# A change to a kernel

A Trainium2 kernel in raw Bass. Each change is traced through the code before it is run; then its result is given, and at the end why.

## The inputs

From the reference program:

~~~python
D_MODEL = 1024
BATCH = 1
SEQ = 256
DEPTH = 2
PLE_DIM = 256
R_HEADS = 4
R_DK = 64
R_DV = 128
R_CHUNK = 128
ROPE_BASE = 10000.0
M_HEADS = 4
M_DK = 64
M_DV = 128
M_CHUNK = 64
M_CONV = 4
AB_MIX = R_HEADS * R_DV + M_HEADS * M_DV
AB_SIZES = (R_HEADS * R_DK, R_HEADS * R_DK, R_HEADS * R_DV, R_HEADS * R_DV,
            M_HEADS * M_DK, M_HEADS * M_DK, M_HEADS * M_DV, M_HEADS * M_DV,
            M_HEADS, M_HEADS)
AB_COLS = sum(AB_SIZES)
N_HEADS = 16
N_KV_GROUPS = 2
HEAD_DIM = 64
CMP_BLOCK = 32
CMP_STRIDE = 16
CMP_HIDDEN = 256
SLC_BLOCK = 64
N_SELECT = 16
WINDOW = 512
Q_BLOCK = 128
NSA_SIZES = (N_HEADS * HEAD_DIM,) + (N_KV_GROUPS * HEAD_DIM,) * 6 + (N_HEADS * 3,)
NSA_COLS = sum(NSA_SIZES)
D_FF = 2816
FFN_CONV = 3
NEG = -1e30
BIG = 1e30
EPS = 1e-6
GRID_W = 64
CTX_LEN = 256
N_EVEN = (DEPTH + 1) // 2
N_ODD = DEPTH // 2
FOURIER_GROUPS = 4
FOURIER_GROUP_DIM = 128
FOURIER_WIDTH = FOURIER_GROUPS * FOURIER_GROUP_DIM
CONV_GROUPS = 4
CONV_WIDTH = 512
def setup_inputs(seed=0):
    out = dict(first_inputs(seed))
    for name, value in second_inputs(seed + 1).items():
        if name != "x":
            out[name + "_2"] = value
    return out
def setup_inputs(seed=0):
    import zlib
    import numpy as np
    out = dict(_drawn_inputs(seed))
    spreads = {}
    factors = {'ab_conv_b': 4.736,
     'ab_ret_norm_g': 5.344,
     'ab_ig_b': 8.0,
     'ab_m_norm_g': 5.768,
     'nsa_norm_g': 7.436,
     'nsa_q_norm_g': 8.0,
     'nsa_k_norm_g': 8.0,
     'nsa_cmp_pos_k': 8.0,
     'nsa_gate_b': 6.603,
     'ffn_norm_g': 2.882,
     'ffn_conv_b': 4.158,
     'ple_norm_g': 4.304,
     'ple_gate_norm_g': 8.0,
     'ctx_2': 13.323,
     'b_mod_2': 5.339,
     'norm_mix_g_2': 7.407,
     'norm_ffn_g_2': 36.559,
     'q_norm_g_2': 64.0,
     'k_norm_g_2': 64.0,
     'sink_logit_2': 8.0,
     'b_router_g_2': 57.612,
     'b_router_e_2': 64.0,
     'nsa_cmp_pos_v': 5.985,
     'c_ctx_2': 2.701}
    for name, (base, spread) in spreads.items():
        noise = np.random.default_rng([zlib.crc32(name.encode()), seed]).standard_normal(out[name].shape)
        drawn = base * np.exp(spread * noise) if base else spread * noise
        out[name] = __import__('jax').numpy.asarray(drawn.astype(out[name].dtype))
    for name, factor in factors.items():
        out[name] = (out[name] * factor).astype(out[name].dtype)
    return out
~~~

## The kernel

This version passes the check below. Parts that the changes do not touch are left out, as marked.

~~~python
from contextlib import ExitStack
import numpy as np
import concourse.bass as bass
from concourse import mybir
F32 = mybir.dt.float32
I32 = mybir.dt.int32
U32 = mybir.dt.uint32
ALU = mybir.AluOpType
ACT = mybir.ActivationFunctionType
AXX = mybir.AxisListType.X
P = 128
D = 1024
T = 256
KC = D // P
# ... lines 15 to 22 left out
RING = 5
PAIRS = NE // 2
NO_TOKEN = 16384
def constant_table():
    entries = []
    def add(name, a):
        a = np.asarray(a, np.float64)
        full = np.zeros((P, a.shape[1]))
        full[:a.shape[0]] = a
        entries.append((name, full))
# ... lines 33 to 81 left out
    def place(name):
        if name in late:
            return late.index(name)
        return len(late) + (0 if name[:4] in ("deca", "head") else 1 if name.startswith("dft") else 2)
    entries.sort(key=lambda e: place(e[0]))
# ... lines 87 to 100 left out
def param_table(x):
    at, cols, o = {}, [], 0
# ... lines 103 to 133 left out
    def step(self, instr, *keys):
        instr.then_inc(self.sem, 1)
        self.n += 1
        for k in keys:
            assert (self.name, k) not in self.table or self.table[self.name, k] == self.n, k
            self.table[self.name, k] = self.n
        return instr
    def settle(self):
        self.eng.wait_ge(self.sem, self.n)
def build_program(nc, a, out, table, PARAM_AT, stop=None):
    ctx = ExitStack()
    with ctx:
        def sb(name, cols, dt=F32):
# ... lines 147 to 149 left out
        X = sb("resid", 4 * D)[:, :].rearrange("p (t d) -> p t d", t=4)
        HTF = sb("normed_t", KC * 512)[:, :]
        HT = HTF.rearrange("p (k t) -> p k t", k=KC)
        XS = sb("scaled", 2 * D)[:, :].rearrange("p (t d) -> p t d", t=2)
        ring = sb("ring", RING * 4096)
        CST = sb("consts", CONST_AT["decay0"][0] + 7760)
        Z = sb("arena", 12288)
        GB = sb("rows_bcast", 2 * D)[:, :].rearrange("p (t d) -> p t d", t=2)
# ... lines 158 to 160 left out
        SM = sb("small", 1024)
        PS = ctx.enter_context(nc.psum_tensor("psum", [P, 8, 512], F32))
        slots = [ring[:, i * 4096:(i + 1) * 4096] for i in range(RING)]
        sems = {n: sem(f"{n}_done") for n in ("pe", "act", "dve", "pool")}
        ring_sem = [sem(f"slot{i}_loaded") for i in range(RING)]
# ... lines 166 to 173 left out
        ident = cst("ident")
        def upto(who, key):
            return table.get((who, key), 1)
# ... lines 177 to 201 left out
        for nm, c0, n in AB_TILES:
# ... lines 203 to 241 left out
        if on("nsa"):
            cols = lambda c0, n: a["nsa_w_in"][0].rearrange("(p k) n -> p k n", k=KC)[:, :, c0:c0 + n]
# ... lines 244 to 272 left out
        owner_of, slot_of, need = {}, {}, {}
        before_moe = {}
        counts, last = [0] * RING, [None] * RING
        for n, (name, parts) in enumerate(stream):
# ... lines 277 to 283 left out
        def W(name):
            return slots[slot_of[name]]
# ... lines 286 to 292 left out
        gates_written = [sem(f"gate_rows{i}_written") for i in range(2)]
        gate_loaded = [sem(f"gate{j}_loaded") for j in range(4)]
        block = ctx.enter_context(nc.Block())
        def freed(eng, tile):
            wait(eng, "dve" if tile.startswith("mod") else "pe", tile + ".used")
# ... lines 298 to 303 stand in the diff
            def __init__(self, eng):
                self.eng = eng
                self.p = Progress("pe", sems["pe"], eng, table)
                self.banks = {}
            def take(self, b, who, key):
                if b in self.banks:
                    wait(self.eng, *self.banks[b])
                self.banks[b] = (who, key)
            def idle_product(self, b, n):
                if b in self.banks:
                    wait(self.eng, *self.banks[b])
                self.eng.matmul(PS[:, b, 0:n], ident, CST[:, 0:n], start=True, stop=True)
            def weights(self, name):
                self.eng.wait_ge(ring_sem[slot_of[name]], need[name])
                return W(name)
# ... lines 319 to 323 left out
        V = Z[:, 2048:3072].rearrange("p (t n) -> p t n", t=2)
        SRG = Z[:, 3072:4096].rearrange("p (t n) -> p t n", t=2)
        MPAD = Z[:, 4096:4096 + 4 * 259].rearrange("p (c t) -> p c t", c=4)
        MQK = Z[:, 5136:6160].rearrange("p (c t) -> p c t", c=4)
        MV = Z[:, 6160:6160 + 1032].rearrange("p (t h e) -> p t h e", t=2, h=4)
        SMO = Z[:, 7200:8224].rearrange("p (t n) -> p t n", t=2)
        RTMP = Z[:, 8224:9248].rearrange("p (j n) -> p j n", j=4)
        PB = Z[:, 9248:9248 + 1536].rearrange("p (b n) -> p b n", b=4)
        EB = Z[:, 10784:10784 + 768].rearrange("p (b n) -> p b n", b=2)
# ... lines 333 to 338 stand in the diff
            return 2 * (t % 2) + hf + (4 if name == "n.mix1" or name == "n.mix0" and t >= 2 else 0)
        def norm_table(ac, p):
            p.step(ac.activation(SM[0:1, 824:825], cst("eps", 1), ACT.Sqrt))
        def norm_act_tile(ac, p, name, t):
            p.step(ac.activation(XS[:, t % 2, :], X[:, t, :], ACT.Square, accum_out=SM[:, 800 + t:801 + t]))
# ... lines 344 to 358 left out
        def norm_dve(dv, p, name, tiles, g, shift=None, scaled=()):
# ... lines 360 to 364 left out
        def norm_columns(dv, p, name, tiles, g, shift=None):
# ... lines 366 to 397 left out
        def rows(te, name, t, bank, reader, n=512, c0=0, src=None, tag=None, last=False, kc=KC, k0=0, within=(-1, None)):
# ... lines 399 to 412 left out
        def ab_pe(te):
# ... lines 414 to 427 left out
            pe.wait_ge(sems["dve"], upto("dve", "ab.if.pad"))
            te.take(2, "act", "ab.f")
            for k in range(KC):
                g = 32 * (k % 4)
                m = pe.matmul(PS[g:g + 32, 2, 0:256], w[:, 8 * k:8 * k + 32], HT[:, k, 0:T], start=(k < 4), stop=(k >= 4))
            p.step(m, "ab.if.done", "ab.if.used")
            for t in range(2):
                pe.wait_ge(sems["dve"], upto("dve", f"ab.rot{t}"))
                te.take(t, "act", f"ab.rt{t}")
                for c in range(4):
                    m = pe.transpose(PS[:, t, P * c:P * c + P], QKR[:, t, P * c:P * c + P], ident)
                p.step(m, f"ab.rtr{t}")
            def group(name, t, bank, reader, steps):
                w = te.weights(name).rearrange("p (k n) -> p k n", k=KC)
                te.take(bank, *reader)
                for k in range(KC):
                    for step in steps.get(k, ()):
# ... lines 445 to 450 stand in the diff
                for j in range(2):
                    m = pe.matmul(PS[0:4, 2, 256 * j:256 * j + 256], cst("gate_sum")[:, 4 * j:4 * j + 4], GPART, start=True, stop=True)
# ... lines 453 to 459 left out
            def ret_scores(h):
                if h == 0:
                    pe.wait_ge(sems["act"], upto("act", "ab.rt1"))
                scores("ret", h, RT, h % 2, ("dve", f"ret.p{h}"))
# ... lines 464 to 470 stand in the diff
                pe.matmul(PS[:, 6, P * g:P * g + P], PB[:, g, 0:P], vv(0), start=True, stop=True)
                pe.matmul(PS[:, 7, P * g:P * g + P], PB[:, g, P:2 * P], vv(0), start=True, stop=False)
                m = pe.matmul(PS[:, 7, P * g:P * g + P], PB[:, g, 2 * P:3 * P], vv(1), start=False, stop=True)
# ... lines 474 to 483 stand in the diff
                    pe.wait_ge(sems["act"], upto("act", "ml.mqk3"))
                    pe.wait_ge(consts_loaded, 16)
                te.take(1, "dve", f"ml.g{h}")
                p.step(pe.matmul(PS[:, 1, 0:256], cst(f"head{h}", 4), G4, start=True, stop=True), f"ml.gb{h}")
                scores("ml", h, MQK, 0, ("dve", f"ml.ps{h}"))
            def ml_values(g):
                pe.wait_ge(sems["dve"], upto("dve", f"ml.p{g}"))
                b0, b1 = ((3, 4), (6, 7))[g // 2]
                if g % 2 == 0:
                    te.take(b0, "dve", f"ml.o0{g // 2}")
                    te.take(b1, "dve", f"ml.o1{g // 2}")
                o = 129 * (g % 2)
                pe.matmul(PS[:, b0, o:o + 129], PB[:, g, 0:P], MV[:, 0, g, :], start=True, stop=True)
                pe.matmul(PS[:, b1, o:o + 129], PB[:, g, P:2 * P], MV[:, 0, g, :], start=True, stop=False)
                m = pe.matmul(PS[:, b1, o:o + 129], PB[:, g, 2 * P:3 * P], MV[:, 1, g, :], start=False, stop=True)
                p.step(m, f"ml.pv{g}")
            def mixed_turn(j, t, b):
                pe.wait_ge(sems["dve"], upto("dve", f"ab.y{j}{t}"))
                te.take(b, "dve", f"ab.yt{j}{t}")
                for c in range(4):
                    m = pe.transpose(PS[:, b, P * c:P * c + P], YTOK[:, t, 512 * j + P * c:512 * j + P * c + P], ident)
                p.step(m, f"ab.ytr{j}{t}")
            def out_half(n, t, b, j, steps):
                w = te.weights(f"ab.out{n}").rearrange("p (k n) -> p k n", k=KC)
                if j == 0:
                    te.take(b, "dve", f"ab.res{n}{t}")
                for k in range(4 * j, 4 * j + 4):
                    for step in steps.get(k, ()):
                        step()
# ... lines 513 to 527 stand in the diff
            pe.wait_ge(sems["dve"], upto("dve", "ab.yt01"))
            out_half(0, 0, 0, 0, {})
            out_half(1, 0, 1, 0, {})
            out_half(0, 1, 5, 0, {})
            out_half(1, 1, 2, 0, {2: [lambda: mixed_turn(1, 0, 3)]})
            mixed_turn(1, 1, 4)
# ... lines 534 to 541 left out
        def ab_act(ac, p):
            for t in range(2):
                norm_act_tile(ac, p, "n.ab", t)
            for c in range(4):
                ac.wait_ge(sems["pe"], upto("pe", f"ab.mqk{c | 1}"))
# ... lines 547 to 549 left out
            p.step(ac.activation(GPART, PS[:, 2, 0:256], ACT.Copy), "ab.parts")
            for t in range(2):
                ac.wait_ge(sems["pe"], upto("pe", f"ab.rtr{t}"))
                p.step(ac.activation(RT[:, :, P * t:P * t + P], PS[:, t, :].rearrange("p (c t) -> p c t", c=4), ACT.Copy),
# ... lines 554 to 557 left out
            p.step(ac.activation(gates4[:, 0:256], PS[0:4, 2, 0:256], ACT.Identity, bias=ig_b), "ab.i")
            p.step(ac.activation(G4, PS[0:4, 2, 256:512], ACT.Identity, bias=fg_b), "ab.f")
            p.settle()
            p.step(ac.activation(gates4[:, 256:512], G4, ACT.Abs), "ab.fabs")
            p.settle()
# ... lines 563 to 578 stand in the diff
                p.step(ac.activation(RTMP[:, 2 * t:2 * t + 2, :].rearrange("p a b -> p (a b)"), PS[:, 6 + t, :], ACT.Square),
# ... lines 580 to 585 stand in the diff
                ac.wait_ge(sems["dve"], upto("dve", f"ml.g{h}"))
                if h >= 2:
                    ac.wait_ge(sems["dve"], upto("dve", f"ml.p{h - 2}"))
                p.step(ac.activation(EB[:, h % 2, 0:256], EB[:, h % 2, 0:256], ACT.Exp, bias=MC[:, h:h + 1], scale=-1.0))
                p.step(ac.activation(EB[:, h % 2, 256:384], EB[:, h % 2, 256:384], ACT.Exp, bias=MC[:, 4 + h:5 + h], scale=-1.0),
                       f"ml.e{h}")
# ... lines 592 to 595 left out
            ac.wait_ge(sems["dve"], upto("dve", "ml.h"))
            p.settle()
            for t in range(2):
                p.step(ac.activation(RTMP[:, 2 * t:2 * t + 2, :].rearrange("p a b -> p (a b)"), HM[:, t, :], ACT.Square),
                       f"ml.sq{t}")
            ac.wait_ge(sems["dve"], upto("dve", "ml.inv"))
# ... lines 602 to 604 left out
        MC = SM[:, 862:890]
# ... lines 606 to 608 left out
        def h4(v):
            return v.rearrange("p (h e) -> p h e", h=4)
        def head_norm_sums(dv, p, tag):
            for t in range(2):
                dv.wait_ge(sems["act"], upto("act", f"{tag}.sq{t}"))
                p.step(dv.tensor_reduce(SR2[:, t, 0:4], h4(RTMP[:, 2 * t:2 * t + 2, :].rearrange("p a b -> p (a b)")), AXX, ALU.add))
# ... lines 615 to 618 left out
        def head_norm_apply(dv, p, tag, src, gate, dst, key):
            dv.wait_ge(sems["act"], upto("act", f"{tag}.rs"))
            for t in range(2):
                p.step(dv.tensor_tensor(h4(dst(t)), h4(src(t)), bc4(SR[:, t, 4:8]), ALU.mult), f"{tag}.n{t}")
                p.settle()
                p.step(dv.tensor_tensor(dst(t), dst(t), gate(t), ALU.mult), f"{key}{t}")
# ... lines 625 to 630 stand in the diff
                q = PS[:, t, :].rearrange("p (h s e) -> p h s e", h=8, s=2)
                o = QKR[:, t, :].rearrange("p (h s e) -> p h s e", h=8, s=2)
                cs = cst(f"cos{t}").unsqueeze(1).to_broadcast([P, 8, 32])
                sn = cst(f"sin{t}").unsqueeze(1).to_broadcast([P, 8, 32])
                tm = [RTMP[:, j, :].rearrange("p (h e) -> p h e", h=8) for j in range(4)]
# ... lines 636 to 640 left out
                p.settle()
                p.step(dv.tensor_tensor(o[:, :, 0, :], tm[0], tm[1], ALU.subtract))
                p.step(dv.tensor_tensor(o[:, :, 1, :], tm[2], tm[3], ALU.add), f"ab.rot{t}")
# ... lines 644 to 649 stand in the diff
                for j in range(1, 4):
                    p.settle()
# ... lines 652 to 657 stand in the diff
            p.settle()
            p.step(dv.tensor_tensor(lf, lf, LN, ALU.subtract))
            p.settle()
            p.step(dv.tensor_tensor_scan(LN, cst("ones", 4), lf, 0.0, ALU.mult, ALU.add))
            p.settle()
            p.step(dv.tensor_tensor(A4, A4, LN, ALU.subtract))
            p.settle()
            p.step(dv.tensor_tensor_scan(G4, A4, A4, 0.0, ALU.max, ALU.max))
            p.settle()
            p.step(dv.tensor_tensor(LN, LN, G4, ALU.add), "ml.rows")
# ... lines 668 to 682 stand in the diff
                    dv.wait_ge(sems["dve"], upto("dve", f"ml.p{h - 2}"))
                gb = PS[:, 1, 0:256]
                p.step(dv.tensor_scalar(EB[:, h % 2, 0:256], gb, MC[:, h:h + 1], None, ALU.max))
                p.step(dv.tensor_scalar(EB[:, h % 2, 256:384], gb[:, P:T], MC[:, 4 + h:5 + h], None, ALU.max), f"ml.g{h}")
            def ml_causal(h):
                dv.wait_ge(sems["pe"], upto("pe", f"ml.s{h}"))
                if h == 0:
                    dv.wait_ge(sems["pe"], upto("pe", "ret.pv3"))
                p.step(dv.tensor_tensor(PB[:, h, :], PS[:, 0, 0:384], cst("causal_mul"), ALU.mult), f"ml.ps{h}")
            def ml_weight(h):
                dv.wait_ge(sems["act"], upto("act", f"ml.e{h}"))
                p.settle()
                p.step(dv.tensor_tensor(PB[:, h, :], PB[:, h, :], EB[:, h % 2, :], ALU.mult), f"ml.p{h}")
# ... lines 696 to 713 stand in the diff
            g_max(3)
            ml_causal(3)
            ml_weight(2)
            ml_weight(3)
            dv.wait_ge(sems["pe"], upto("pe", "ml.pv3"))
            dv.wait_ge(sems["act"], upto("act", "ml.em"))
# ... lines 720 to 751 left out
        def mod_products(dv, p, i, first, end):
            for m_, k in MOD_PAIRS[first:end]:
                v, b = m_ // 2, m_ // 2 % 2
                name = f"mod{i}.{m_}"
                if k == 0:
                    dv.wait_ge(ring_sem[slot_of[name]], need[name])
# ... lines 758 to 770 left out
        def mod_sum(te, i, v):
            te.eng.wait_ge(sems["dve"], upto("dve", f"mod{i}.{2 * v + 1}.used"))
# ... lines 773 to 788 left out
        def mod_columns_pool(po, i):
            po.wait_ge(rows_written[i], 32 * 6)
            for r in range(2):
                po.dma_start(MODC[:, i, r], mod_dram[i, r].rearrange("(v p k) -> p v k", v=6, p=P)).then_inc(modc_loaded[i], 16)
            po.wait_ge(sems["dve"], upto("dve", f"mod{i}.col"))
# ... lines 794 to 810 left out
        DOWN_BANK = {1: 6, 2: 7, 7: 4, 4: 5, 6: 1, 5: 2, 3: 0}
        DOWN_V = GB[:, 0, 0:512]
        DOWN_S = [[HT[:, x:8:4, 256 + P * b:384 + P * b] for x in range(4)] for b in range(2)]
        XS0, XS1 = two_of(XS[:, 0, :]), two_of(XS[:, 1, :])
        low = [HT[:, o:o + 4, 0:256].rearrange("p (j a) n -> p j a n", j=2) for o in (0, 4)]
        DOWN_T = [[XS0, XS1, two_of(Z[:, 11264:12288])],
# ... lines 817 to 827 left out
        DOWN_LEFT = {1: hidden_at(0, 0), 2: hidden_at(1, 0), 3: sum_at(3), 4: hidden_at(1, 1), 5: sum_at(0), 6: sum_at(1), 7: sum_at(2)}
        DOWN_RIGHT = {1: weight_at(0, 0), 2: weight_at(1, 0), 3: weight_at(1, 1), 4: total_at(2), 5: weight_at(0, 1), 6: total_at(0), 7: total_at(1)}
        def ffn_pe(te, i):
# ... lines 831 to 836 left out
            def product(which, pairs, key=None):
                b, left, right = DOWN_BANK[which], DOWN_LEFT[which], DOWN_RIGHT[which]
# ... lines 839 to 844 left out
            def down(d):
                te.weights(f"ffn{i}.down{d}")
                for j in (2 * d, 2 * d + 1):
# ... lines 848 to 862 left out
                    if first:
                        pe.wait_ge(sems["dve"], upto("dve", f"ffn{i}.t4.{d}"))
# ... lines 865 to 872 left out
            def down_last():
# ... lines 874 to 879 left out
                for d in (4, 5):
                    pe.wait_ge(sems["dve"], upto("dve", f"ffn{i}.s{d}"))
                    pe.wait_ge(sems["dve"], upto("dve", f"ffn{i}.t4.{d}"))
# ... lines 883 to 937 left out
        def ffn_dve(dv, p, i):
# ... lines 939 to 951 left out
            def hidden_sums(d):
                n = 2 if d < 5 else 1
                a = lambda k, t: GT[:, 4 * d + k:4 * d + 2 * n:2, P * t:P * t + P]
                s1, s2, s3, s4 = [DOWN_S[d % 2][x][:, 0:n] for x in range(4)]
                if d >= 2:
                    dv.wait_ge(sems["pe"], upto("pe", f"ffn{i}.down{d - 2}.used"))
# ... lines 958 to 964 left out
            def weight_sums(d, halves=(0, 1)):
                name = f"ffn{i}.down{d}"
                dv.wait_ge(ring_sem[slot_of[name]], need[name])
                if d >= 2:
                    dv.wait_ge(sems["pe"], upto("pe", f"ffn{i}.down{d - 2}.used"))
# ... lines 970 to 972 left out
                t2, t3, t4 = DOWN_T[d]
# ... lines 974 to 1003 left out
            dv.wait_ge(sems["pe"], upto("pe", f"ffn{i}.up10.used"))
# ... lines 1005 to 1017 left out
            def done(which):
                dv.wait_ge(sems["pe"], upto("pe", f"ffn{i}.p{which}"))
# ... lines 1020 to 1156 left out
        def nsa_pe(te):
# ... lines 1158 to 1181 left out
            def hidden_sums():
                te.take(7, "act", "nsa.hidt")
                for v in range(2):
                    pe.wait_ge(sems["act"], upto("act", f"nsa.part{v}"))
# ... lines 1186 to 1251 left out
            pe.wait_ge(sems["dve"], upto("dve", "nsa.t4"))
# ... lines 1253 to 1409 left out
        def nsa_dve(dv, p):
# ... lines 1411 to 1462 left out
            def summed(which, dst, part, key):
                dv.wait_ge(sems["pe"], upto("pe", f"nsa.p{which}"))
# ... lines 1465 to 1475 left out
            for n in range(2):
                dv.wait_ge(ring_sem[slot_of[f"nsa.q{n}"]], need[f"nsa.q{n}"])
# ... lines 1478 to 1614 left out
        EY = Z[:, 8192:12288].rearrange("p (c t) -> p c t", c=8)
        RES = Z[:, 0:1024].rearrange("p (b n) -> p b n", b=2)
        quarter = lambda v: v.rearrange("p (k n) -> p k n", k=4)
# ... lines 1618 to 1640 left out
        def em_pe(te):
# ... lines 1642 to 1660 left out
            def token_rest():
# ... lines 1662 to 1664 left out
                pe.wait_ge(sems["dve"], upto("dve", "em.a.t2"))
# ... lines 1666 to 1671 left out
                pe.wait_ge(sems["dve"], upto("dve", "em.a.t4"))
                pe.wait_ge(sems["dve"], upto("dve", "em.a.22"))
                product("a", 4, EA22, ET4["a"], "p4", first=False)
            def columns(nm):
# ... lines 1676 to 1679 left out
                pe.wait_ge(sems["dve"], upto("dve", f"em.{nm}.t2"))
# ... lines 1681 to 1684 left out
                pe.wait_ge(sems["dve"], upto("dve", f"em.{nm}.t4"))
# ... lines 1686 to 1700 left out
            pe.wait_ge(sems["dve"], upto("dve", "em.sums"))
# ... lines 1702 to 1723 left out
            halves = {(1, 1): EY[:, 4:8, 0:256], (1, 2): EY[:, 0:4, 0:256], (2, 2): EY[:, 0:4, 256:512]}
# ... lines 1725 to 1783 left out
        def em_dve(dv, p):
# ... lines 1785 to 1793 left out
            def weight_sums(nm):
                name = f"em.{nm}"
                dv.wait_ge(ring_sem[slot_of[name]], need[name])
# ... lines 1797 to 1863 left out
            halves = lambda v, c: (v[:, c:c + 2, 0:256], v[:, c:c + 2, 256:512])
# ... lines 1865 to 1887 left out
            for n in range(2):
                dv.wait_ge(ring_sem[slot_of[f"em.out{n}"]], need[f"em.out{n}"])
# ... lines 1890 to 1902 left out
            def summed(which, q, part, dst, key):
                dv.wait_ge(sems["pe"], upto("pe", f"em.o{which}{q}"))
# ... lines 1905 to 2190 left out
        class Experts:
            def __init__(self, layer, nt, following):
# ... lines 2193 to 2227 left out
                else:
                    at_tables = CST[:, CONST_AT["axcos0"][0]:][:, 0:4096]
                    self.homes = ["free", "own0", "own1", "own2", "mid", "top", "tables", "own3", "own4", "parts", "normed"]
                    parts = [X[:, 2:4, :].rearrange("p t d -> p (t d)"), GB[:, 1, :], Z[:, 2048:3072]]
# ... lines 2232 to 2270 left out
            def weights(self, c, q, h, o, n):
                for part in self.slots[self.tile(c, q, h) % self.ns]:
                    if o < part.shape[1]:
                        return part[:, o:o + n]
                    o -= part.shape[1]
            def loaded(self, pe, c, q):
                for h in range(self.lanes):
                    n = self.tile(c, q, h)
                    pe.wait_ge(self.w_loaded[n % self.ns], 16 * len(self.slots[n % self.ns]) * (n // self.ns + 1))
# ... lines 2280 to 2286 left out
            def load_weights(self, sp, n):
# ... lines 2288 to 2300 left out
                elif home == "top" and self.nt == 4:
                    sp.wait_ge(sems["pe"], upto("pe", "em.out0.used"))
# ... lines 2303 to 2312 left out
                for part in self.slots[i]:
                    sp.dma_start(part, src[:, o:o + part.shape[1]]).then_inc(self.w_loaded[i], 16)
                    o += part.shape[1]
            def last_part(self, n, i):
# ... lines 2317 to 2319 left out
                rows, cols = (slice(0, 4), slice(0, 2), slice(2, 4))[i], slice(512 * (i > 0), 512 * (i > 0) + 512)
# ... lines 2321 to 2330 left out
            def sp(self, sp, tiles):
# ... lines 2332 to 2338 left out
                sp.wait_ge(sems["pe"], upto("pe", f"{self.L}.out1.{self.groups - 1}"))
# ... lines 2340 to 2458 left out
            def pe(self, te):
# ... lines 2460 to 2548 left out
                with pe.If(n > 0):
# ... lines 2550 to 2552 left out
                    with pe.Fori(0, n) as j:
# ... lines 2554 to 2575 left out
                        m.then_inc(self.t2, 1)
# ... lines 2577 to 2603 left out
            def act(self, ac, p, after):
# ... lines 2605 to 2640 left out
                ac.activation(SM[0:1, 831:832], cst("ones", 1)[:, 0:1], ACT.Copy).then_inc(self.y, 1)
                with ac.If(n > 0):
                    with ac.Fori(0, n) as j:
                        ac.wait_ge(self.picked, j + 1)
                        ac.activation(OXA, PS[:, 0, :], ACT.Copy).then_inc(self.xa, 1)
                        ac.wait_ge(self.t1, j + 1)
                        ac.activation(OXT.rearrange("p (h j) r -> p j h r", h=2), PS[:, 1, :].rearrange("p (j h r) -> p j h r", j=4, h=2),
                                      ACT.Copy).then_inc(self.xt, 1)
                        ac.wait_ge(self.t2, j + 1)
                        ac.activation(OHS, PS[:, 4, :].rearrange("p (j r) -> p j r", j=4)[:, :, 0:64], ACT.Silu).then_inc(self.sl, 1)
                        ac.wait_ge(self.m2, j + 1)
                        ac.activation(OYB, PS[:, 6, :], ACT.Copy).then_inc(self.block, 1)
                        ac.wait_ge(self.slots_turned, j + 1)
                        ac.activation(self.OSL[:, 0:P * self.nt], PS[:, 3, 0:P * self.nt], ACT.Copy).then_inc(self.slots_of, 1)
# ... lines 2655 to 2670 left out
            def dve(self, dv, p):
# ... lines 2672 to 2777 left out
                def weighted(c, n, kind):
                    if kind == 0:
                        dv.wait_ge(sems["pe"], upto("pe", f"{L}.out{n}.{c}"))
                    cols = slice(512 * n, 512 * n + 512)
                    p.step(dv.scalar_tensor_tensor(out=self.YW[kind][:, cols], in0=PS[:, 6 + n, :], scalar=SLOT_GATE[:, c:c + 1],
                                                   in1=GB[:, kind, cols], op0=ALU.mult, op1=ALU.mult), f"{L}.{('yx', 'yc')[kind]}{n}.{c}")
                def add(c, i, *keys):
                    t, n = self.units[i]
                    dv.wait_ge(sems["pe"], upto("pe", f"{L}.sum{i}.{c}"))
                    xr = X[:, t, 512 * n:512 * n + 512]
                    p.step(dv.tensor_tensor(xr, xr, PS[:, self.unit_bank[i], :], ALU.add), f"{L}.add{i}.{c}", *keys)
# ... lines 2789 to 2819 left out
                with dv.If(n_over > 0):
# ... lines 2821 to 2825 left out
                    with dv.Fori(0, n_over) as j:
# ... lines 2827 to 2841 left out
                        for i, (t, h) in enumerate(self.units):
                            dv.wait_ge(self.made, 2 * nt * j + i + 1)
                            cols = slice(512 * h, 512 * h + 512)
                            dv.tensor_tensor(self.OUT, PS[:, (5, 0)[i % 2], :], GB[:, t // 2, cols], ALU.mult).then_inc(self.added, 1)
                            dv.wait_ge(self.added, 4 * nt * j + 2 * i + 1)
                            dv.tensor_tensor(X[:, t, cols], X[:, t, cols], self.OUT, ALU.add).then_inc(self.added, 1)
# ... lines 2848 to 2862 left out
            def pool(self, po):
                L = self.L
                for t in range(self.nt):
                    po.wait_ge(sems["act"], upto("act", f"{L}.xm{t}0"))
                    po.wait_ge(sems["act"], upto("act", f"{L}.xm{t}1"))
                    po.dma_start(xm_dram[P * t:P * t + P, :], XM[:, t, :]).then_inc(self.xm_written, 16)
                po.wait_ge(sems["dve"], upto("dve", f"{L}.list"))
                po.wait_ge(self.xm_written, 16 * self.nt)
                for c in range(1, self.groups):
                    po.wait_ge(sems["pe"], upto("pe", f"{L}.turn1.{max(c - 2, 0)}"))
# ... lines 2873 to 2875 left out
        def gate_rows(po, j, layer, v):
            for r in range(2 - layer):
                po.dma_start(GB[:, r, :], mod_dram[layer, r:r + 1, D * v:D * v + D].to_broadcast([P, D])).then_inc(gate_loaded[j], 16)
        @block.sync
        def _(sp):
            sp.dma_start(X[:, 0:2, :], a["x"].rearrange("o (t p) d -> p (o t) d", p=P)).then_inc(x_loaded, 16)
            sp.dma_start(CST[:, 0:P + 1], a["consts"][:, 0:P + 1]).then_inc(ident_loaded, 16)
            sp.dma_start(PRM[:, :], a["params"]).then_inc(params_loaded, 16)
            for i_, (name, parts) in enumerate(stream[:moe_at[0]]):
                load_tile(sp, name, parts)
                if i_ == 1:
                    sp.dma_start(CST[:, P + 1:CONST.shape[1]], a["consts"][:, P + 1:]).then_inc(consts_loaded, 16)
                if i_ == 8:
                    sp.dma_start(X[:, 2:4, :], a["ctx_2"].rearrange("o (t p) d -> p (o t) d", p=P)).then_inc(ctx_loaded, 16)
# ... lines 2890 to 2895 left out
            for n in range(2):
                for t in range(2):
                    sp.wait_ge(sems["dve"], upto("dve", (f"moe1.x{t}" if n else "moe1.left") if on("out") else "end"))
                    cols = slice(512 * n, 512 * n + 512)
                    sp.dma_start(out[0, P * t:P * t + P, cols], X[:, t, cols]).then_inc(out_sem, 16)
            sp.wait_ge(out_sem, 64)
# ... lines 2902 to 2908 stand in the diff
                mod_columns_pool(po, 0)
                mod_columns_pool(po, 1)
                for i in range(2):
                    po.wait_ge(gates_written[i], 16 * 4)
                po.wait_ge(sems["pe"], upto("pe", "em.b.used"))
                gate_rows(po, 0, 0, 2)
            if on("moe0"):
                po.wait_ge(sems["dve"], upto("dve", "em.res03"))
                gate_rows(po, 1, 0, 5)
                moe[0].pool(po)
            if on("at"):
                po.wait_ge(sems["dve"], upto("dve", "moe0.end"))
                gate_rows(po, 2, 1, 2)
            if on("out"):
                po.wait_ge(sems["dve"], upto("dve", "at.res11"))
# ... lines 2924 to 3028 left out
~~~

## The check

Each version is built for the chip and then run in the instruction-level simulator with its race detector on. The run must end, and the outputs must be finite and agree with the reference within bounds. A version can fail by a data race, a semaphore race, a deadlock, NaN or inf, wrong values, a read of memory that it has not written, or a refusal by the build. The simulator fills memory that was never written with NaN and refuses most reads of bytes that still belong to an earlier tile.

## Change 1, to the kernel above

~~~diff
--- before.py
+++ after.py
@@ -298,6 +298,8 @@
         def load_tile(sp, name, parts):
             if owner_of[name]:
                 freed(sp, owner_of[name])
+            if name in ("ab.out0", "ab.out1"):
+                freed(sp, "ab.rg" if name == "ab.out0" else "ab.mv")
             for view, src in parts:
                 sp.dma_start(view(W(name)), src).then_inc(ring_sem[slot_of[name]], 16)
         class Tensor:
@@ -333,6 +335,20 @@
         YH = HT[:, :, 256:512]
         YTOK = XS
         gates4 = SM[0:4, :]
+        AB_HALF = [[HT[:, 4 * kh:4 * kh + 4, P * t:P * t + P] for kh in range(2)] for t in range(2)]
+        AB_S = [X[:, 2 + x // 2, 512 * (x % 2):512 * (x % 2) + 512].rearrange("p (k t) -> p k t", k=4) for x in range(4)]
+        quarter = lambda v: v.rearrange("p (k n) -> p k n", k=4)
+        AB_T = {"v": [quarter(XS[:, 0, :]), quarter(XS[:, 1, :]), quarter(GB[:, 0, :])],
+                "rg": [quarter(slots[2][:, 1024 * x:1024 * x + 1024]) for x in (1, 2, 3)],
+                "mv": [quarter(slots[3][:, 1024 * x:1024 * x + 1024]) for x in (1, 2, 3)]}
+        AB_BANKS = {"v": (3, 4, 5, 6), "rg": (3, 4, 5, 2), "mv": (3, 4, 5, 2)}
+        AB_PLACE = {1: (0, 0), 2: (0, 1), 6: (1, 0), 7: (1, 1), 5: (2, 0), 3: (2, 1), 4: (3, 0)}
+        AB_U = [Z[:, 11552 + 256 * x:11808 + 256 * x] for x in range(2)]
+        def ab_block(nm, c, n):
+            return W(f"ab.{nm}").rearrange("p (k n) -> p k n", k=8)[:, 4 * c:4 * c + 4, 256 * n:256 * n + 256]
+        def ab_product(nm, which):
+            b, o = AB_PLACE[which]
+            return PS[:, AB_BANKS[nm][b], 256 * o:256 * o + 256]
         def norm_bank(name, t, hf):
             if (name, t) == ("n.mix1", 0):
                 return 4 - hf
@@ -445,6 +461,24 @@
                         step()
                     m = pe.matmul(PS[:, bank, :], HT[:, k, P * t:P * t + P], w[:, k, :], start=(k == 0), stop=(k == KC - 1))
                 p.step(m, f"{name}.t{t}", *([f"{name}.used"] if t else []))
+            def block_product(nm, steps):
+                te.weights(f"ab.{nm}")
+                t2, t3, t4 = AB_T[nm]
+                s1, s2, s3, s4 = AB_S
+                sides = {1: (AB_HALF[0][0], ab_block(nm, 0, 0)), 2: (AB_HALF[0][1], ab_block(nm, 1, 0)), 3: (s4, ab_block(nm, 1, 1)),
+                         4: (AB_HALF[1][1], t4), 5: (s1, ab_block(nm, 0, 1)), 6: (s2, t2), 7: (s3, t3)}
+                for i, which in enumerate((1, 2, 6, 7, 5, 3, 4)):
+                    if i % 2 == 0:
+                        te.take(AB_BANKS[nm][i // 2], "dve", f"ab.{nm}.r{i // 2}")
+                    if which == 6:
+                        pe.wait_ge(sems["dve"], upto("dve", f"ab.{nm}.sums"))
+                    left, right = sides[which]
+                    for k in range(4):
+                        for step in steps.get(4 * i + k, ()):
+                            step()
+                        m = pe.matmul(ab_product(nm, which), left[:, k, :], right[:, k, :], start=k == 0, stop=k == 3)
+                    if i % 2 or i == 6:
+                        p.step(m, f"ab.{nm}.p{i // 2}", *([f"ab.{nm}.used"] if i == 6 else []))
             def gate_rows():
                 pe.wait_ge(consts_loaded, 16)
                 pe.wait_ge(sems["act"], upto("act", "ab.parts"))
@@ -464,7 +498,7 @@
             def ret_values(g):
                 pe.wait_ge(sems["dve"], upto("dve", f"ret.p{g}"))
                 if g == 0:
-                    pe.wait_ge(sems["act"], upto("act", "ab.v1"))
+                    pe.wait_ge(sems["dve"], upto("dve", "ab.v.r3"))
                     te.take(6, "dve", "ret.n0")
                     te.take(7, "dve", "ret.n1")
                 vv = lambda t: V[:, t, P * g:P * g + P]
@@ -474,10 +508,10 @@
                 p.step(m, f"ret.pv{g}")
             def gate_columns():
                 pe.wait_ge(sems["dve"], upto("dve", "ml.rows"))
-                te.take(4, "dve", "ml.cols")
+                te.take(2, "dve", "ml.cols")
                 for t in range(2):
-                    pe.transpose(PS[:, 4, 4 * t:4 * t + 4], gates4[:, 0 + P * t:P * t + P], ident[0:4, 0:4])
-                    m = pe.transpose(PS[:, 4, 8 + 4 * t:12 + 4 * t], gates4[:, 256 + P * t:256 + P * t + P], ident[0:4, 0:4])
+                    pe.transpose(PS[:, 2, 4 * t:4 * t + 4], gates4[:, 0 + P * t:P * t + P], ident[0:4, 0:4])
+                    m = pe.transpose(PS[:, 2, 8 + 4 * t:12 + 4 * t], gates4[:, 256 + P * t:256 + P * t + P], ident[0:4, 0:4])
                 p.step(m, "ml.colt")
             def ml_scores(h):
                 if h == 0:
@@ -513,15 +547,13 @@
                     m = pe.matmul(PS[:, b, :], YH[:, k, P * t:P * t + P], w[:, k, :], start=(k == 0), stop=(k == KC - 1))
                 if j == 1:
                     p.step(m, f"ab.out{n}.t{t}", *([f"ab.out{n}.used"] if t else []))
-            group("ab.v", 0, 3, ("act", "ab.v0"), {2: [gate_rows]})
-            group("ab.v", 1, 4, ("act", "ab.v1"), {})
-            group("ab.rg", 0, 5, ("act", "ab.rg0"), {0: [lambda: ret_scores(0), lambda: ret_scores(1)], 2: [gate_columns],
-                                                     4: [lambda: ret_values(0), lambda: ret_scores(2)],
-                                                     6: [lambda: ret_values(1), lambda: ret_scores(3)]})
-            group("ab.rg", 1, 2, ("act", "ab.rg1"), {1: [lambda: ret_values(2)], 3: [lambda: ret_values(3)]})
-            group("ab.mv", 0, 3, ("dve", "ab.mv0"), {})
-            group("ab.mv", 1, 4, ("dve", "ab.mv1"), {0: [lambda: ml_scores(0)], 4: [lambda: mixed_turn(0, 0, 5), lambda: mixed_turn(0, 1, 2)],
-                                                     6: [lambda: ml_scores(1)]})
+            block_product("v", {4: [gate_rows]})
+            block_product("rg", {0: [lambda: ret_scores(0), lambda: ret_scores(1)], 4: [gate_columns],
+                                 8: [lambda: ret_values(0), lambda: ret_scores(2)],
+                                 12: [lambda: ret_values(1), lambda: ret_scores(3)],
+                                 17: [lambda: ret_values(2)], 21: [lambda: ret_values(3)]})
+            block_product("mv", {14: [lambda: ml_scores(0)], 22: [lambda: mixed_turn(0, 0, 6), lambda: mixed_turn(0, 1, 7)],
+                                 26: [lambda: ml_scores(1)]})
             group("ab.mo", 0, 5, ("act", "ab.mo0"), {2: [lambda: ml_values(0)], 3: [lambda: ml_scores(2)], 6: [lambda: ml_values(1)],
                                                      7: [lambda: ml_scores(3)]})
             group("ab.mo", 1, 2, ("act", "ab.mo1"), {3: [lambda: ml_values(2)], 6: [lambda: ml_values(3)]})
@@ -563,16 +595,19 @@
             p.step(ac.activation(gates4[:, 256:512], gates4[:, 256:512], ACT.Exp, scale=-1.0))
             p.settle()
             p.step(ac.activation(gates4[:, 256:512], gates4[:, 256:512], ACT.Ln, bias=cst("ones", 4)[:, 0:1]), "ab.ln")
+            def first_product(nm, before=None):
+                ac.wait_ge(sems["pe"], upto("pe", f"ab.{nm}.p0"))
+                if before:
+                    ac.wait_ge(sems["dve"], upto("dve", f"ab.{before}.r2"))
+                p.step(ac.activation(AB_U[0], ab_product(nm, 1), ACT.Copy), f"ab.{nm}.u")
+            first_product("v")
+            for c in range(4):
+                ac.wait_ge(sems["dve"], upto("dve", f"ml.conv{c}"))
+                p.step(ac.activation(MQK[:, c, :], RTMP[:, c, :], ACT.Silu), f"ml.mqk{c}")
+            first_product("rg", "v")
             for t in range(2):
-                ac.wait_ge(sems["pe"], upto("pe", f"ab.v.t{t}"))
-                p.step(ac.activation(V[:, t, :], PS[:, 3 + t, :], ACT.Copy), f"ab.v{t}")
-                if t == 0:
-                    for c in range(4):
-                        ac.wait_ge(sems["dve"], upto("dve", f"ml.conv{c}"))
-                        p.step(ac.activation(MQK[:, c, :], RTMP[:, c, :], ACT.Silu), f"ml.mqk{c}")
-            for t in range(2):
-                ac.wait_ge(sems["pe"], upto("pe", f"ab.rg.t{t}"))
-                p.step(ac.activation(SRG[:, t, :], PS[:, (5, 2)[t], :], ACT.Silu), f"ab.rg{t}")
+                ac.wait_ge(sems["dve"], upto("dve", "ab.rg.r3"))
+                p.step(ac.activation(SRG[:, t, :], SRG[:, t, :], ACT.Silu), f"ab.rg{t}")
             ac.wait_ge(sems["pe"], upto("pe", "ret.pv3"))
             p.settle()
             for t in range(2):
@@ -580,6 +615,7 @@
                        f"ret.sq{t}")
             ac.wait_ge(sems["dve"], upto("dve", "ret.inv"))
             p.step(ac.activation(SR[:, :, 4:8], SR[:, :, 0:4], ACT.Sqrt), "ret.rs")
+            first_product("mv", "rg")
             ac.wait_ge(sems["dve"], upto("dve", "ml.cols"))
             p.step(ac.activation(MC[:, 16:24], MC[:, 8:16], ACT.Exp, scale=-1.0), "ml.em")
             for h in range(4):
@@ -625,6 +661,56 @@
         def ab_dve(dv, p):
             p.step(dv.memset(W("ab.if")[:, 64:96], 0.0), "ab.if.pad")
             norm_dve(dv, p, "n.ab", (0, 1), lambda t: g_ab)
+            s1, s2, s3, s4 = AB_S
+            p.settle()
+            p.step(dv.tensor_tensor(s1, AB_HALF[1][0], AB_HALF[1][1], ALU.add))
+            p.step(dv.tensor_tensor(s3, AB_HALF[0][0], AB_HALF[1][0], ALU.subtract))
+            p.settle()
+            p.step(dv.tensor_tensor(s2, s1, AB_HALF[0][0], ALU.subtract))
+            p.settle()
+            p.step(dv.tensor_tensor(s4, AB_HALF[0][1], s2, ALU.subtract))
+            def block_sums(nm, halves=(0, 1)):
+                name = f"ab.{nm}"
+                dv.wait_ge(ring_sem[slot_of[name]], need[name])
+                b11, b12, b21, b22 = ab_block(nm, 0, 0), ab_block(nm, 0, 1), ab_block(nm, 1, 0), ab_block(nm, 1, 1)
+                t2, t3, t4 = AB_T[nm]
+                if 0 in halves:
+                    p.step(dv.tensor_tensor(t3, b22, b12, ALU.subtract))
+                    p.settle()
+                    p.step(dv.tensor_tensor(b12, b12, b11, ALU.subtract))
+                if 1 in halves:
+                    p.settle()
+                    p.step(dv.tensor_tensor(t2, b22, b12, ALU.subtract))
+                    p.settle()
+                    p.step(dv.tensor_tensor(t4, b21, t2, ALU.subtract), f"{name}.sums")
+            def block_results(nm, place, parts=(0, 1, 2, 3)):
+                u, v = AB_U
+                def add(out, x, which, *key):
+                    cut = (lambda w: w.rearrange("p (h e) -> p h e", h=2)) if len(out.shape) == 3 else lambda w: w
+                    p.step(dv.tensor_tensor(out, cut(x), cut(ab_product(nm, which)), ALU.add), *key)
+                if 0 in parts:
+                    dv.wait_ge(sems["act"], upto("act", f"ab.{nm}.u"))
+                    add(place(0, 0), u, 2, f"ab.{nm}.r0")
+                for part in parts:
+                    if part:
+                        dv.wait_ge(sems["pe"], upto("pe", f"ab.{nm}.p{part}"))
+                    if part == 1:
+                        p.settle()
+                        add(u, u, 6)
+                        p.settle()
+                        add(v, u, 7, f"ab.{nm}.r1")
+                    if part == 2:
+                        p.settle()
+                        add(u, u, 5)
+                        add(place(1, 1), v, 5)
+                        p.settle()
+                        add(place(0, 1), u, 3, f"ab.{nm}.r2")
+                    if part == 3:
+                        p.settle()
+                        add(place(1, 0), v, 4, f"ab.{nm}.r3")
+            in_v = lambda t, n: V[:, t, 256 * n:256 * n + 256]
+            in_mv = lambda t, n: MV[:, t, 2 * n:2 * n + 2, 0:128]
+            in_rg = lambda t, n: SRG[:, t, 256 * n:256 * n + 256]
             dv.wait_ge(consts_loaded, 16)
             for t in range(2):
                 dv.wait_ge(sems["pe"], upto("pe", f"ab.qk.t{t}"))
@@ -644,6 +730,8 @@
             p.step(dv.memset(MPAD[:, :, 0:3], 0.0))
             p.step(dv.memset(MV[:, :, :, 128:129], 1.0))
             for c in range(4):
+                if c == 2:
+                    block_sums("v")
                 dv.wait_ge(sems["act"], upto("act", f"ab.mpad{c}"))
                 p.settle()
                 p.step(dv.tensor_scalar(RTMP[:, c, :], MPAD[:, c, 0:256], ab_cw[:, c:c + 1], ab_cb[:, c:c + 1], ALU.mult, ALU.add))
@@ -652,6 +740,9 @@
                     p.step(dv.scalar_tensor_tensor(out=RTMP[:, c, :], in0=MPAD[:, c, j:j + 256],
                                                    scalar=ab_cw[:, 4 * j + c:4 * j + c + 1], in1=RTMP[:, c, :],
                                                    op0=ALU.mult, op1=ALU.add), *([f"ml.conv{c}"] if j == 3 else []))
+            dv.wait_ge(sems["dve"], upto("dve", "ab.if.pad"))
+            dv.wait_ge(sems["pe"], upto("pe", "ab.if.used"))
+            block_sums("rg")
             dv.wait_ge(sems["act"], upto("act", "ab.ln"))
             lf, LN, A4 = G4, gates4[:, 256:512], gates4[:, 0:256]
             p.step(dv.tensor_scalar(lf, lf, 0.0, None, ALU.min))
@@ -668,15 +759,17 @@
             def ret_decay(h):
                 dv.wait_ge(sems["pe"], upto("pe", f"ret.s{h}"))
                 p.step(dv.tensor_tensor(PB[:, h, :], PS[:, h % 2, 0:384], cst(f"decay{h}"), ALU.mult), f"ret.p{h}")
+            block_results("v", in_v)
             ret_decay(0)
             ret_decay(1)
             dv.wait_ge(sems["pe"], upto("pe", "ml.colt"))
-            p.step(dv.tensor_copy(MC[:, 0:16], PS[:, 4, 0:16]), "ml.cols")
+            p.step(dv.tensor_copy(MC[:, 0:16], PS[:, 2, 0:16]), "ml.cols")
+            block_results("rg", in_rg, (0,))
+            block_sums("mv", (0,))
             ret_decay(2)
+            block_sums("mv", (1,))
             ret_decay(3)
-            def values_in(t):
-                dv.wait_ge(sems["pe"], upto("pe", f"ab.mv.t{t}"))
-                p.step(dv.tensor_copy(MV[:, t, :, 0:128], h4(PS[:, 3 + t, :])), f"ab.mv{t}")
+            block_results("rg", in_rg, (1, 2, 3))
             def g_max(h):
                 dv.wait_ge(sems["pe"], upto("pe", f"ml.gb{h}"))
                 if h >= 2:
@@ -696,18 +789,20 @@
             def mixer_columns(j):
                 for t in range(2):
                     dv.wait_ge(sems["pe"], upto("pe", f"ab.ytr{j}{t}"))
-                    p.step(dv.tensor_tensor(YH[:, 4 * j:4 * j + 4, P * t:P * t + P], h4(PS[:, ((5, 2), (3, 4))[j][t], :]),
+                    p.step(dv.tensor_tensor(YH[:, 4 * j:4 * j + 4, P * t:P * t + P], h4(PS[:, ((6, 7), (3, 4))[j][t], :]),
                                             bc4(g_ret if j == 0 else g_m), ALU.mult), f"ab.yt{j}{t}")
             head_norm_sums(dv, p, "ret")
             head_norm_apply(dv, p, "ret", lambda t: PS[:, 6 + t, :], lambda t: SRG[:, t, :], lambda t: YTOK[:, t, 0:512], "ab.y0")
-            values_in(0)
+            block_results("mv", in_mv, (0,))
             g_max(0)
             ml_causal(0)
+            block_results("mv", in_mv, (1,))
             mixer_columns(0)
+            block_results("mv", in_mv, (2,))
             g_max(1)
             ml_causal(1)
             ml_weight(0)
-            values_in(1)
+            block_results("mv", in_mv, (3,))
             ml_weight(1)
             g_max(2)
             ml_causal(2)
@@ -2902,7 +2997,7 @@
         @block.gpsimd
         def _(po):
             p = Progress("pool", sems["pool"], po, table)
-            po.wait_ge(ring_sem[slot_of["ab.mqk"]], need["ab.mqk"])
+            po.wait_ge(sems["pe"], upto("pe", "ab.v.used"))
             for i in range(2):
                 po.dma_start(GB[:, i, :], a["ple_norm_g"][i:i + 1, :].to_broadcast([P, D])).then_inc(emb_sem[i], 16)
             if on("mod"):
~~~

### Trace

**Step 1. The diff, hunk by hunk.**
- `load_tile`: the loads of `ab.out0` and `ab.out1` also wait for `ab.rg.used` and `ab.mv.used`.
- Definitions: `AB_HALF` (HT), `AB_S` (X rows 2 and 3), `AB_T` (XS, GB[:,0], slots 2 and 3), `AB_BANKS`, `AB_PLACE`, `AB_U` (Z 11552..12064).
- PE: `block_product` does seven quarter-size products per weight; `ret_values(0)` waits for `ab.v.r3`; `gate_columns` moves from bank 4 to bank 2; the v, rg and mv groups are replaced; mixed turns 0 move to banks 6 and 7.
- ACT: `first_product` copies product 1 into `AB_U[0]`; SRG gets its Silu in place.
- DVE: S sums, `block_sums`, `block_results`; `values_in` goes; `mixer_columns(0)` reads banks 6 and 7.
- Pool: the GB load waits for `ab.v.used`.

**Step 2. Is the algebra right?**
Write A for the token halves and B for the weight blocks. s1=A21+A22, s3=A11-A21, s2=s1-A11, s4=A12-s2. Then t3=B22-B12, B12 becomes T1=B12-B11, t2=B22-T1 and t4=B21-t2, which is the negated usual T4.
The results are C11=P1+P2; u=P1+P6; v=u+P7; u+P5+P3=C12; v+P5=C22; v+P4=C21, where the plus sign matches the negated t4. `sides` pairs each number with its operands, product 5 reading the overwritten B12. The values agree.

**Step 3. Are the S and T buffers free?**
S lives in X[:,2:4]. The ctx load follows `if i_ == 8` on the SP queue. The stream is not printed; if `ab.out1` is at index 8 or earlier, as slots 2 and 3 suggest, `freed(sp, "ab.mv")` comes before that load.
T for v lies in XS and GB[:,0]. DVE has waited for `ab.qk.t*`, which PE issues after the norm transposes, so XS is free. GB is protected by the Pool wait for `ab.v.used`.
T for rg goes in slot 2 after `ab.if.used`. T for mv goes in slot 3 after `block_results("v")` has waited for `ab.v.p3`, the same step as `ab.v.used`. The added load waits cover both reloads.

**Step 4. Banks inside a block.**
For v: P1,P2 in bank 3; P6,P7 in 4; P5,P3 in 5; P4 in 6. Each product is a finished start/stop group before its neighbour starts, so clearing has_written bits for the bank loses no open sum, as the Trainium skill's PSUM page describes. Insertions between k steps go to banks 0, 1, 2, 6 and 7, never to the bank being accumulated.
Keys p0..p2 come after the odd i, so ACT reads P1 only after P2 is complete. `r0` waits for `ab.v.u`, so retaking bank 3 through `r0` also covers ACT's read.
`gate_columns` takes bank 2 after `ab.f`, and rg's P4 takes it after `ml.cols`. `mixed_turn(0,0,6)` takes bank 6 after `ret.n0`, bank 7 after `ret.n1`.

**Step 5. Can the queues lock?**
PE v: `gate_rows` at step 4 needs `ab.parts`; product 6 needs `ab.v.sums`, which DVE makes at c=2 with only a ring wait. ACT then gets `ab.v.p0`, and the Silus follow the convolutions.
PE rg: bank 3 needs `ab.v.r0`, made after `ml.rows`. Scores 0 and 1 at step 0 feed ret_decay 0 and 1; step 4 feeds `ml.colt`; steps 8 and 12 need p0, p1 and `r3`; steps 17 and 21 need ret.p2 and ret.p3, made before DVE asks for rg.p1.
PE mv: step 22 needs `ab.y00`, which needs `ret.rs`, issued by ACT before `first_product("mv", "rg")`. Step 26 needs `ml.g0` and `ml.ps0`, made before mixer_columns(0). No cycle appears.

**Step 6. U and the gate rows.**
ACT rewrites `AB_U[0]` for rg after `ab.v.r2`, the last read of u, and for mv after `ab.rg.r2`. AB_U[1] is DVE-only, with `p.settle()` between dependent steps. The arena beyond EB starts at 11552; whether an unprinted view lies there is left out. SRG's Silu waits for `ab.rg.r3`, and DVE reads SRG after `ret.rs`, later on ACT's queue.

**Step 7. Who orders the consumers of V and MV?**
For V, `ret_values(0)` now waits for `ab.v.r3`, the last write. For MV, `ml_values(0)` is unchanged: it waits for `ml.p0`, then `te.take(b0, ...)` and `te.take(b1, ...)` with b0=3, b1=4.
In the old code bank 4's registered reader was `("dve", "ab.mv1")`, so `take(4)` also waited for the copy of token tile 1. Now `take(3)` waits for `ab.mv.r0` and `take(4)` for `ab.mv.r1`.
The third matmul reads `MV[:, 1, g, :]` with g=0. Those columns belong to `in_mv(1, 0)` = `MV[:, 1, 0:2, 0:128]`, written by `add(place(1, 0), v, 4, f"ab.{nm}.r3")`.

**Step 8. Does another wait imply r3?**
DVE order is mv.r2, g_max(1), ml_causal(1), `ml_weight(0)` giving ml.p0, then `block_results("mv", in_mv, (3,))` giving r3, then `ml_weight(1)`. So the count for ml.p0 is lower than that for r3.
On PE after the mv block: `group("ab.mo", 0, 5, ...)` waits for its ring slot and takes bank 5, waiting for `ab.mv.r2`. k=0 and k=1 have no insertions; k=2 calls `ml_values(0)`. Bank 2, whose reader is `ab.mv.r3`, is taken only by `group("ab.mo", 1, 2, ...)`, later. `ml_scores(1)` waited only for ml.g0 and ml.ps0, earlier still.
PE may therefore pass `ml.p0` and read MV[:,1,0,:] while DVE writes it. `ml_values(1)` waits for ml.p1, past r3, so only g=0 is exposed. The write-read pair has no ordering edge.

**Step 9. Weighing.**
The arithmetic, the bank turns and the slot reuse hold on the printed lines, and no lock was found. The removed wait on `ab.mv1`, formerly carried by bank 4, has no successor. The missing edge exists on every schedule; stale values are only a possible outcome of it. The forecast is that the race detector reports PE's read of MV in `ml_values(0)` against DVE's write of `ab.mv.r3`.

Verdict before the run: it fails with a data race (chance of passing: 5 in 100).

### Result

The version failed with a data race.

~~~text
RaceCondition: Single-core race (core 0)
READ(arena) without proper synchronization with prior op WRITE(arena) which is DVE instruction #105, but this READ is only synchronized with DVE instructions through #104.
Prior Instruction I-2392 : DVE TensorTensor wait:S[dve_done]>=104 out=[dt.float32@arena_set+6676:[[12288, 128], [129, 2], [1, 128]]] in=[dt.float32@arena_set+11808:[[12288, 128], [1, 256]], dt.float32@psum_set+1024:[[4096, 128], [1, 256]]] op=AluOpType.add  update:S[dve_done]++1
Current Instruction I-6068 :  PE Matmult out=[dt.float32@psum_set+2048:[[4096, 128], [1, 129]]] in=[dt.float32@arena_set+6676:[[12288, 128], [1, 129]], dt.float32@arena_set+9504:[[12288, 128], [1, 128]]] start_tensor_calc=False stop_tensor_calc=True tile_size=(128, 128) tile_position=(0, 0)  update:S[pe_done]++1
~~~

## Trying a fix

Step 8 found it: DVE #105 is `ab.mv.r3`, writing arena 6676 = 6160 + 516, `MV[:, 1, 0:2, 0:128]`; #104 is `ml.p0`, and PE's third `ml_values(0)` matmul is the reader. A PE wait for `ab.mv.r3` supplies the edge without moving DVE work.

~~~diff
--- before.py
+++ after.py
@@ -523,4 +523,6 @@
             def ml_values(g):
                 pe.wait_ge(sems["dve"], upto("dve", f"ml.p{g}"))
+                if g == 0:
+                    pe.wait_ge(sems["dve"], upto("dve", "ab.mv.r3"))
                 b0, b1 = ((3, 4), (6, 7))[g // 2]
                 if g % 2 == 0:
~~~

The wait puts every MV write before the first value matmul, and PE's program order carries it to heads 1 to 3. No lock should follow: `ab.mv.r3` needs `ab.mv.p3`, which PE has issued, and DVE work before it needs only scores and turns inside the mv block. The remaining risk is a hidden second fault, such as an unprinted view over `AB_U` or the later ctx load into X; the printed waits make that less likely than a pass. Chance of passing: 83 in 100.

The patched version passed the check.

The run bears out the missing edge, and the patch cures it. No chip run of the patched version is shown. The forecast's "needs only scores and turns inside the mv block" is false: `ml_weight(0)` also waits for ACT's `ml.e0`. That adds no lock, because `ml_values(0)` already waited for `ml.p0`, which DVE makes just before `ab.mv.r3`; the one further need of the new wait is `ab.mv.p3`. The first two matmuls of `ml_values(0)` read token tile 0, so they do not need the new wait, which could stand before the third. Moving `block_results("mv", in_mv, (3,))` before `ml_weight(0)` would also serve by the printed lines; it was not run.

## Why change 1 failed

The rule that decides the case is the race detector's: a read must be synchronized with the prior write itself, and not only with an earlier instruction of the same engine. Before the change, the retake of bank 4 carried that order as a side effect. The Trainium skill's overview says that engines are ordered only by semaphores, so a chip is exposed to stale or partial values too (not run).

The trace in hindsight. Steps 7 and 8 decided it, and both hold: bank 4's retake stopped covering token tile 1, and `ml.p0` precedes `ab.mv.r3`.

Step 3 rested on the left-out stream for the ctx load and for which weight slot 3 held, and step 6 left open whether an unprinted view shares the arena from 11552. The pass of the patched version shows no fault from these in the simulator, and no lock for step 5; it does not show the left-out lines themselves.

To carry over. When a change alters which step a wait stands for, as the retake of a PSUM bank does here, find each read that was ordered only through that wait, and check that a remaining wait, direct or through another engine, reaches the count of the last write to what it reads, or a later one.
